# A change to a kernel

A Trainium2 kernel in raw Bass. Each change is traced through the code before it is run; then its result is given, and at the end why.

## The inputs

From the reference program:

~~~python
D_MODEL = 1024
BATCH = 1
SEQ = 1024
DEPTH = 1
DEC_BATCH = 8
DEC_SEQ = 16
PAST_LEN = 256
CHUNK = 64
HEAD_DIM = 64
D_MIX = D_MODEL
D_FOX = D_MIX // 4
H_FOX = D_FOX // HEAD_DIM
D_BAND = D_MIX // 4
H_BAND = D_BAND // HEAD_DIM
D_LRU = D_MIX // 2
LRU_BLOCKS = 8
LRU_BW = D_LRU // LRU_BLOCKS
LRU_CONV = 4
RGLRU_C = 8.0
BAND_PREV = 8
BAND_LEN = (BAND_PREV + 1) * CHUNK
BAND_KEEP = BAND_PREV * CHUNK
REL_CLIP = 128
N_REL = REL_CLIP + CHUNK
D_FF = 3 * D_MODEL
FFN_CONV = 3
FOX_QBLOCK = 128
RMS_EPS = 1e-6
NEG_INF = -1e30
ATTN_SCALE = HEAD_DIM ** -0.5
SPLIT_SIZES = (D_FOX, D_FOX, D_FOX, H_FOX, D_LRU, D_LRU, D_BAND, D_BAND, D_BAND)
N_IN = 3 * D_FOX + H_FOX + 2 * D_LRU + 3 * D_BAND
kernel_name = 'hybrid_streaming_encoder_step'
~~~

The reference program's inputs, by name, type and shape:

~~~text
x_prompt: float32 [1, 1024, 1024]
x_sample: float32 [8, 16, 1024]
cache_fox_k: float32 [1, 8, 256, 4, 64]
cache_fox_v: float32 [1, 8, 256, 4, 64]
cache_fox_logf: float32 [1, 8, 256, 4]
cache_band_k: float32 [1, 8, 256, 4, 64]
cache_band_v: float32 [1, 8, 256, 4, 64]
state_lru_h: float32 [1, 8, 512]
state_lru_conv: float32 [1, 8, 3, 512]
state_ffn_conv: float32 [1, 8, 2, 3072]
norm_g: float32 [1, 4, 1024]
w_in: float32 [1, 1024, 2564]
b_forget: float32 [1, 4]
lru_conv_w: float32 [1, 4, 512]
lru_conv_b: float32 [1, 512]
lru_wa: float32 [1, 8, 64, 64]
lru_ba: float32 [1, 512]
lru_wx: float32 [1, 8, 64, 64]
lru_bx: float32 [1, 512]
lru_lambda: float32 [1, 512]
rel_bias: float32 [1, 4, 192]
w_out: float32 [1, 1024, 1024]
w_up: float32 [1, 1024, 6144]
ffn_conv_w: float32 [1, 3, 3072]
ffn_conv_b: float32 [1, 3072]
w_down: float32 [1, 3072, 1024]
~~~

## The kernel

This version passes the check below. Parts that the changes do not touch are left out, as marked.

~~~python
from contextlib import ExitStack
import concourse.bass as bass
from concourse import mybir
F32 = mybir.dt.float32
F32R = mybir.dt.float32r
BF16 = mybir.dt.bfloat16
ALU = mybir.AluOpType
ACT = mybir.ActivationFunctionType
AX = mybir.AxisListType
P = 128
D = 1024
KD = D // P
SEQ = 1024
NPT = SEQ // P
NS, TS = 8, 16
T = SEQ + NS * TS
NT = T // P
CW = T // 3
PAST = 256
CHUNK, HD = 64, 64
H = 4
DH = H * HD
DL = 512
LT = DL // P
LCONV, FCONV = 4, 3
DFF = 3072
FT = DFF // P
FG = 2
NG = FT // FG
NREL = 192
BANDW = 640
EPS = 1e-6
QS = -(HD ** -0.5)
BIG = 1e30
START = 3e38
SK = PAST + TS
LH = LCONV - 1
LPAD = LH + SEQ + NS * (LH + TS)
LW = LPAD - LH
FH = FCONV - 1
FPAD = FH + SEQ + NS * (FH + TS)
FW = FPAD - FH
C_FQ, C_FK, C_FV, C_FA = 0, DH, 2 * DH, 3 * DH
C_X = 3 * DH + H
C_Y = C_X + DL
C_BQ = C_Y + DL
C_BK, C_BV = C_BQ + DH, C_BQ + 2 * DH
UNITS = [("x", C_X), ("x", C_X + 256), ("y", C_Y), ("y", C_Y + 256), ("fk", C_FK), ("fv", C_FV),
         ("bk", C_BK), ("bv", C_BV), ("fq", C_FQ), ("bq", C_BQ)]
KV = ("fk", "fv", "bk", "bv")
NU = len(UNITS)
MIX_OF_X = [0, 1, 6, 7]
def projection_outputs():
    outs = []
    for u, (kind, _) in enumerate(UNITS):
        first = {"x": 2 * u, "y": 2 * (u - 2)}.get(kind, 0)
        outs += [(kind, u, first + c) for c in range(3 if kind in KV else 2)]
    for j, after in enumerate(GATES_AFTER):
        at = outs.index(after) + 1
        outs[at:at] = [("gate_r", None, j), ("gate_i", None, j)]
    at = outs.index(("bv", 7, 2)) + 1
    outs[at:at] = [("fa", None, 0)]
    return outs
GATES_AFTER = [("y", 2, 1), ("fk", 4, 0), ("fv", 5, 1), ("bk", 6, 1)]
OUTS = projection_outputs()
NO = len(OUTS)
KV_OUTS = [n for n, out in enumerate(OUTS) if out[0] in KV]
def last_output(u):
    return max(n for n, o in enumerate(OUTS) if o[1] == u)
def attention_steps():
    fox = [("pf", h, i) for i in range(NPT) for h in range(H)]
    band = [("pb", h, i) for i in range(NPT) for h in range(H)]
    pairs = range(NS // 2)
    def with_keys(steps):
        n = len(steps) - 2 * len(pairs)
        mixed = [x for p in pairs for x in (("kt", p), steps[n + 2 * p], steps[n + 2 * p + 1])]
        return steps[:n] + mixed
    turns = {k: [(k, c) for c in range(3)] for k in ("kf", "kb")}
    return (turns["kf"] + fox[:20] + turns["kb"] + with_keys(fox[20:]) + [("sf", p) for p in pairs] + with_keys(band[:16]) + [("sb", p) for p in pairs]
            + band[16:])
STEPS = attention_steps()
NSTEP = len(STEPS)
REAL = [n for n, st in enumerate(STEPS) if st[0][0] != "k"]
COUNT = {n: r for r, n in enumerate(REAL)}
NREAL = len(REAL)
KEY_TURNS = [n for n, st in enumerate(STEPS) if st[0] == "kt"]
FIRST = {kind: min(n for n in REAL if STEPS[n][0] == kind) for kind in ("pf", "sf", "pb", "sb")}
LAST = {kind: max(n for n in REAL if STEPS[n][0] == kind) for kind in ("pf", "sf", "pb", "sb")}
REL_FILL_AT, SAMPLE_TABLES_AT, BAND_TABLES_AT = 9, 13, FIRST["sf"] - 12
OUT_SPLITS = [LAST["sb"] + 4 + 2 * q for q in range(6)]
def key_blocks(step):
    if step[0] == "pf":
        return 0, step[2] + 1
    first = max(0, step[2] - 4)
    return first, step[2] - first + 1
def stage_stores():
    lots = []
    for kind in KV:
        for tg in range(3):
# ... lines 100 to 111 left out
            lots.append(lot)
    return lots
STORES = stage_stores()
def stores_until(slot, s):
    return sum(len(STORES[q]) for q in range(s + 1) if q % 2 == slot)
def bank_of(q):
    return (6 + q) % 8
class Chain:
    def __init__(self, eng, sem):
        self.eng, self.sem, self.base, self.n = eng, sem, 0, 0
    def __call__(self, ins):
        self.n += 1
        ins.then_inc(self.sem, 1)
        self.eng.wait_ge(self.sem, self.base + self.n)
def encoder_step(nc, i, o):
    with ExitStack() as ctx:
        def sb(name, shape, dt=F32, stack=ctx):
            return stack.enter_context(nc.sbuf_tensor(name, shape, dt))
        def sem(name):
            return ctx.enter_context(nc.semaphore(name))
# ... lines 132 to 137 left out
        stat = sb("stat", [P, 320])
# ... lines 139 to 166 left out
        raw = sb("raw", [P, 2, 1024])
# ... lines 168 to 191 left out
            probs = sb("probs", [P, 2, 1024], F32, s)
# ... lines 193 to 204 left out
        fa_rows = probs_t[0:H, :, :].rearrange("p a b -> p (a b)")[:, 0:T]
        cum_rows = probs[0:H, 0, 0:SEQ]
        one_rows = probs[0:H, 1, 0:SEQ]
        rel_rows = k_rows[:, 0:6, :].rearrange("p a b -> p (a b)").rearrange("p (h c) -> p h c", h=H)
        state_rows = probs_t[:, 1, 512:1024]
        PS = ctx.enter_context(nc.psum_tensor("PS", [P, 8, 512], F32))
        x1_dram = nc.dram_tensor("x1_scratch", [T, D], F32, kind="Internal").ap()
        cum_dram = nc.dram_tensor("cum_scratch", [H, SEQ], F32, kind="Internal").ap()
        rel_dram = nc.dram_tensor("rel_scratch", [P, H * 384], F32, kind="Internal")
        kv_dram = {k + "_scr": nc.dram_tensor(k + "_scratch", [T, DH], F32, kind="Internal").ap() for k in ("bk", "bv")}
# ... lines 215 to 225 left out
        w_down = i["w_down"][0]
        def rows_of(p_ap, s_ap, t):
            return p_ap[t * P:(t + 1) * P, :] if t < NPT else s_ap
        def tile_rows(ap, t0, n):
            return ap[t0 * P:(t0 + n) * P, :].rearrange("(c p) d -> p c d", p=P)
        def lru_const(k, j):
            return chan[:, 0, k * LT + j:k * LT + j + 1]
        lam = chan[:, 0, 7 * LT:8 * LT]
        h0 = chan[:, 0, 32:64].rearrange("p (b j) -> p b j", j=LT)
        lru_hist = chan[:, 2, 0:96].rearrange("p (b k j) -> p b k j", k=LH, j=LT)
        ffn_const = chan[:, 1, 0:96]
        ffn_hist = chan[:, 3:6, :].rearrange("p s c -> p (s c)").rearrange("p (b k j) -> p b k j", k=FH, j=FT)
        SS0, RM0, RR0 = 0, 9, 18
        SP4 = 28
        EPSC = 32
        RMIN, RSUM, RINV = 40, 42, 44
        SS1, SS2, SS3 = 48, 57, 66
        BF_ = 76
        BLK = 80
        TMP = 88
        chan_loaded = sem("chan_loaded")
        chan_turned = sem("chan_turned")
        chan_ready = sem("chan_ready")
        gain_loaded = sem("gain_loaded")
        gain2_loaded = sem("gain2_loaded")
        gain3_loaded = sem("gain3_loaded")
        consts_ready = sem("consts_ready")
        pool_step = sem("pool_step")
        act_step = sem("act_step")
        dve_step = sem("dve_step")
        x_loaded = [sem(f"x_loaded{k}") for k in range(3)]
# ... lines 257 to 305 left out
        scores_used = sem("scores_used")
        exp_ready = sem("exp_ready")
        probs_ready = sem("probs_ready")
        probs_turned = sem("probs_turned")
        probs_t_ready = sem("probs_t_ready")
        att_out = sem("att_out")
        att_out_used = sem("att_out_used")
        res_loaded = sem("res_loaded")
        mixed = sem("mixed")
        mix_sq = sem("mix_sq")
        x1_ready = sem("x1_ready")
# ... lines 317 to 332 left out
        added = sem("added")
        x1_loaded = sem("x1_loaded")
        f_sq = sem("f_sq")
        f_normed = sem("f_normed")
        y_final = sem("y_final")
        ffn_turned = sem("ffn_turned")
        ffn_rows_ready = sem("ffn_rows_ready")
        stored = sem("stored")
        R_OUT = 2 * NU
        R_FFN = R_OUT + 8
        ZERO_AT = 6
        MIX_AHEAD = 3
        FIRST_SPLITS = (2, 3)
        def mixed_banks(t):
            return 6 if t % 2 == 0 else 2
        def turned_x(t):
            b0 = 6 - 2 * (t % 2)
            return PS[:, b0:b0 + 2, :].rearrange("p b (k c) -> p (b k) c", c=P)
        block = ctx.enter_context(nc.Block())
        @block.sync
        def _(sp):
            for t in range(3):
                sp.dma_start(x_in[:, t, :], rows_of(xp, xs, t)).then_inc(x_loaded[t], 16)
                if t == 0:
                    sp.dma_start(gains[:, 0, :], i["norm_g"][0, 0:1, :].to_broadcast([P, D]))\
                      .then_inc(gain_loaded, 16)
            def load_half(r, dst, src):
                if r >= 2:
                    sp.wait_ge(w_lo_ready, r - 1)
                sp.dma_start(dst, src).then_inc(raw_loaded[r % 2], 16)
            def load_in(r):
                c0 = UNITS[r // 2][1]
                k0 = 4 * (r % 2)
                load_half(r, raw[:, r % 2, :].rearrange("p (k c) -> p k c", k=4),
                          w_in[k0 * P:(k0 + 4) * P, c0:c0 + 256].rearrange("(k p) c -> p k c", p=P))
            load_in(0)
            load_in(1)
            for t in range(3, NT):
                sp.wait_ge(y_ready, t - 2)
                sp.dma_start(x_in[:, t % 3, :], rows_of(xp, xs, t)).then_inc(x_loaded[t % 3], 16)
            for r in range(2, 2 * NU):
                load_in(r)
                if r == 4:
                    sp.dma_start(fa_raw[:, :, :], w_in[:, C_FA:C_FA + H].rearrange("(k p) c -> p k c", p=P))\
                      .then_inc(fa_loaded, 16)
            for q in range(8):
                r = R_OUT + q
                h, k0 = q // 4, 2 * (q % 4)
                load_half(r, raw[:, r % 2, :].rearrange("p (k c) -> p k c", k=2),
                          w_out[k0 * P:(k0 + 2) * P, h * 512:(h + 1) * 512].rearrange("(k p) c -> p k c", p=P))
            sp.wait_ge(y_ready, NT)
            for g in range(2):
                sp.dma_start(gains[:, g, :], i["norm_g"][0, 1 + g:2 + g, :].to_broadcast([P, D]))\
                  .then_inc(gain2_loaded, 16)
            def load_group_half(g, r0, k):
                sp.wait_ge(w_lo_ready, r0 + k - 1)
                if k < 2 * FG:
                    sp.dma_start(raw[:, k % 2, :].rearrange("p (k c) -> p k c", k=KD),
                                 w_up[:, bass.ds(g * (FG * P) + (k % 2 * DFF + k // 2 * P), P)]
                                 .rearrange("(k p) c -> p k c", p=P)).then_inc(raw_loaded[k % 2], 16)
                else:
                    sp.dma_start(raw[:, k % 2, :], w_down[bass.ds(g * (FG * P) + (k - 2 * FG) * P, P), :])\
                      .then_inc(raw_loaded[k % 2], 16)
            for k in range(2):
                load_group_half(0, R_FFN, k)
            for t in range(NT):
                if t == 0:
                    sp.wait_ge(att_out_used, NREAL)
                else:
                    sp.wait_ge(x1_ready, t)
                sp.dma_start(x_res[:, :], rows_of(xp, xs, t)).then_inc(res_loaded, 16)
            for k in range(2, 6):
                load_group_half(0, R_FFN, k)
            with sp.Fori(1, NG) as g:
                for k in range(6):
                    load_group_half(g, g * 6 + R_FFN, k)
            sp.wait_ge(y2_ready, NT)
            sp.dma_start(gains[:, 0, :], i["norm_g"][0, 3:4, :].to_broadcast([P, D])).then_inc(gain3_loaded, 16)
            sp.wait_ge(x1_stored, 16 * NT)
            sp.wait_ge(val_done, FT)
            sp.dma_start(x1_back[:, :, :], x1_dram.rearrange("(c p) d -> p c d", p=P)).then_inc(x1_loaded, 16)
            for t in range(NT):
                sp.wait_ge(y_final, t + 1)
                sp.dma_start(rows_of(yp, ys, t), f_acc[:, t, :]).then_inc(y_stored, 16)
            sp.wait_ge(y_stored, 16 * NT)
        @block.gpsimd
        def _(pool):
# ... lines 420 to 439 left out
            for slot, row, src in loads:
                pool.dma_start(chan_rows[row:row + src.shape[0], slot, :], src).then_inc(chan_loaded, 16)
            assert len(loads) == 12
            step(pool.memset(gate_w[:, :, :, :], 0.0))
# ... lines 444 to 466 left out
            pool.affine_select(out=upper[:, :], in_=upper[:, :], compare_op=ALU.is_ge, fill=0.0, base=0,
                               pattern=[[1, SK]], channel_multiplier=-1).then_inc(att_tables, 1)
            blk = stat[:, BLK:BLK + NS]
            step(pool.memset(blk, 1.0))
# ... lines 471 to 507 left out
            pool.dma_start(k_rows[:, :, :], tile_rows(kv_dram["bk_scr"], 0, NT)).then_inc(k_loaded, 16)
            pool.dma_start(band_bias[:, :, BANDW - 256:], skewed).then_inc(rel_skewed, 16)
            for b2 in range(2):
                for h in range(H):
                    src = bass.AP(rel_dram, 127 + h * 384, [[pitch - 1, TS], [1, P + TS]])
                    row = 64 * b2 + TS * h
                    pool.dma_start(band_bias_s[row:row + TS, P:SK], src).then_inc(rel_skewed, 16)
            def load_cache_k(name):
                src = i[name][0].rearrange("b (k p) h d -> p b k (h d)", p=P)
                for half, dst in enumerate((cache_k_low, cache_k_high)):
                    pool.dma_start(dst[:, :, :, :], src[:, 4 * half:4 * half + 4]).then_inc(cache_k_loaded, 16)
            def load_cache_v(name):
                src = i[name][0].rearrange("b (k p) h d -> p b k (h d)", p=P)
                for half in range(2):
                    pool.dma_start(cache_v[:, 4 * half:4 * half + 4, :, :], src[:, 4 * half:4 * half + 4])\
                        .then_inc(cache_v_loaded, 16)
# ... lines 524 to 527 left out
            load_cache_k("cache_band_k")
            pool.wait_ge(att_out, COUNT[LAST["sf"]] + 1)
            load_cache_v("cache_band_v")
            for t in range(NT):
# ... lines 532 to 546 left out
        def _(act):
            step = Chain(act, act_step)
            def norm_hi(t):
                act.wait_ge(x_turned, t + 1)
                act.activation(act_hi[:, :, t * P:(t + 1) * P], turned_x(t), ACT.Copy).then_inc(hi_ready, 1)
            def split_hi(r, dst):
                act.wait_ge(raw_loaded[r % 2], 16 * (r // 2 + 1))
                act.activation(dst, raw[:, r % 2, :], ACT.Copy).then_inc(w_hi_ready, 1)
            def split_unit_half(u, half):
                split_hi(2 * u + half, w_hi[:, u % 3, half * 1024:(half + 1) * 1024])
            for t in range(NT):
# ... lines 558 to 562 left out
                act.activation(stat[:, RM0 + t:RM0 + t + 1], stat[:, SS0 + t:SS0 + t + 1], ACT.Sqrt,
                               scale=1.0 / D, bias=stat[:, EPSC:EPSC + 1]).then_inc(rms_ready, 1)
                if t >= 1:
                    norm_hi(t - 1)
# ... lines 567 to 569 left out
            def split_unit(u):
                if u >= 3:
                    act.wait_ge(out_done, last_output(u - 3) + 1)
                for half in range(2):
                    split_unit_half(u, half)
# ... lines 575 to 579 left out
            for n, (kind, u, j) in enumerate(OUTS):
# ... lines 581 to 598 left out
                elif kind in ("gate_r", "gate_i"):
# ... lines 600 to 605 left out
                    act.activation((gate_r, gate_i)[g][:, :].rearrange("p (b c) -> p b c", b=3),
                                   banks[:, :, 0:LW // 3], ACT.Sigmoid, bias=lru_const(5 + g, j)).then_inc(out_used, 1)
                    if g:
                        act.wait_ge(out_used, n + 1)
# ... lines 610 to 619 left out
                elif kind in ("fq", "bq"):
                    act.wait_ge(conv_ready, LT)
                    act.wait_ge(out_done, n + 1)
                    act.activation(mix[:, (0 if kind == "fq" else 6) + j, :].rearrange("p (b c) -> p b c", b=3),
                                   banks[:, :, 0:CW], ACT.Copy, scale=QS).then_inc(out_used, 1)
                    if kind == "fq" and j == 0:
                        act.wait_ge(state_turned, 1)
                        act.activation(state_rows[0:36, :], PS[0:36, 7, :], ACT.Copy).then_inc(rows_ready, 1)
                        act.wait_ge(fa_arg_ready, 1)
                        act.activation(stat[:, TMP + 72:TMP + 108], stat[:, TMP + 36:TMP + 72], ACT.Exp, scale=-1.0)\
                           .then_inc(fa_exp_ready, 1)
                elif kind == "fa":
                    act.wait_ge(lru_done, LT)
                    act.wait_ge(out_done, n + 1)
                    act.activation(fa_rows.rearrange("p (b c) -> p b c", b=3), banks[0:H, :, 0:CW], ACT.Copy)\
                       .then_inc(out_used, 1)
                if u is not None and n == last_output(u) and u + 3 < NU:
                    split_unit(u + 3)
            def widths(n):
                st = STEPS[n]
                return SK if st[0][0] == "s" else P * key_blocks(st)[1]
            def turned_back(r):
                n = REAL[r]
                act.wait_ge(probs_turned, r + 1)
                if r >= 2:
                    act.wait_ge(att_out, r - 1)
                if r == 1:
                    act.wait_ge(stored, 16 * 6)
                w = 3 * P if STEPS[n][0][0] == "s" else widths(n)
                act.activation(probs_t[:, r % 2, 0:w], PS[:, 4:6, :].rearrange("p b c -> p (b c)")[:, 0:w], ACT.Copy)\
                   .then_inc(probs_t_ready, 1)
            def out_split(q):
                if q == 0:
                    act.wait_ge(att_out, COUNT[LAST["sb"]] + 1)
                split_hi(R_OUT + q, w_hi[:, q // 2, (q % 2) * 1024:(q % 2 + 1) * 1024])
            for r, n in enumerate(REAL):
                act.wait_ge(scores_used, n + 1)
                act.activation(probs[:, r % 2, 0:widths(n)], probs[:, r % 2, 0:widths(n)], ACT.Exp, scale=-1.0,
                               bias=stat[:, RMIN + r % 2:RMIN + r % 2 + 1],
                               accum_out=stat[:, RSUM + r % 2:RSUM + r % 2 + 1]).then_inc(exp_ready, 1)
                if r >= 1:
                    turned_back(r - 1)
                if n in OUT_SPLITS:
                    out_split(OUT_SPLITS.index(n))
            turned_back(NREAL - 1)
            act.wait_ge(att_out_used, NREAL)
            def mix_hi(t):
                act.activation(act_hi[:, :, t * P:(t + 1) * P], mix[:, :, t * P:(t + 1) * P], ACT.Copy)\
                   .then_inc(hi_ready, 1)
            mix_hi(0)
            for q in (6, 7):
                split_hi(R_OUT + q, wx_hi[:, (q - 6) * 1024:(q - 5) * 1024])
            for t in range(1, MIX_AHEAD):
                mix_hi(t)
            def split_group_half(q, k):
                act.wait_ge(raw_loaded[k % 2], q)
                act.activation(w_hi[:, k // 2, (k % 2) * 1024:(k % 2 + 1) * 1024], raw[:, k % 2, :], ACT.Copy)\
                   .then_inc(w_hi_ready, 1)
            def landed(g, k):
                return (g * 3 + (R_FFN // 2 + k // 2 + 1)) * 16
            def h2_half(t):
                act.wait_ge(y2_turned, t + 1)
                act.activation(act_hi[:, :, t * P:(t + 1) * P],
                               PS[:, 4:6, :].rearrange("p b (k c) -> p (b k) c", c=P), ACT.Copy).then_inc(h2_hi, 1)
            for t in range(NT):
# ... lines 685 to 691 left out
                if t >= 1:
                    act.wait_ge(x1_stored, 16 * t)
                    act.wait_ge(y2_ready, t)
                act.wait_ge(mixed, t + 1)
                step(act.activation(x1[:, :], PS[:, s0:s0 + 2, :].rearrange("p b c -> p (b c)"), ACT.Square,
                                    accum_out=stat[:, SS1 + t:SS1 + t + 1]))
                act.activation(stat[:, SS1 + t:SS1 + t + 1], stat[:, SS1 + t:SS1 + t + 1], ACT.Sqrt, scale=1.0 / D,
                               bias=stat[:, EPSC:EPSC + 1]).then_inc(mix_sq, 1)
                if t >= 1:
                    h2_half(t - 1)
                act.wait_ge(x1_ready, t + 1)
                step(act.activation(y2[:, :], x1[:, :], ACT.Square, accum_out=stat[:, SS2 + t:SS2 + t + 1]))
                act.activation(stat[:, SS2 + t:SS2 + t + 1], stat[:, SS2 + t:SS2 + t + 1], ACT.Sqrt, scale=1.0 / D,
                               bias=stat[:, EPSC:EPSC + 1]).then_inc(x1_sq, 1)
            h2_half(NT - 1)
            for k in range(2, 6):
                split_group_half(landed(0, k), k)
            act.wait_ge(x1_stored, 16 * NT)
            def ffn_tile(j, c):
                if c:
                    act.wait_ge(f_lo_ready, j)
                act.wait_ge(gate_done, j + 1)
                act.activation(gate_pad[:, FH:FH + 2 * CW].rearrange("p (b c) -> p b c", b=2), PS[:, 0:2, 0:CW],
                               ACT.Copy)
                act.activation(gate_pad[:, FH + 2 * CW:FH + SEQ], PS[:, 2, 0:SEQ - 2 * CW], ACT.Copy)
                act.activation(gate_pad[:, FH + SEQ:].rearrange("p (b c) -> p b c", b=NS)[:, :, FH:],
                               PS[:, 2, SEQ - 2 * CW:CW].rearrange("p (b c) -> p b c", b=NS), ACT.Copy)\
                   .then_inc(gate_evac, 1)
                act.wait_ge(fconv_ready, j + 1)
                act.activation(gate_conv[:, :], gate_conv[:, :], ACT.Gelu_apprx_tanh).then_inc(gelu_ready, 1)
            def ffn_hi(j, c):
                act.wait_ge(f_ready, j + 1)
                act.activation(f_hi[:, c, :], gate_pad[:, FH:FH + T], ACT.Copy).then_inc(f_hi_ready, 1)
            def ffn_group(g, more):
                for c in range(FG):
                    ffn_tile(g * FG + c, c)
                    ffn_hi(g * FG + c, c)
                    if more:
                        act.wait_ge(val_done, g * FG + (c + 1))
                        for half in range(2):
                            split_group_half(landed(g + 1, 2 * c + half), 2 * c + half)
                if more:
                    act.wait_ge(down_done, g * 18 + 18)
                    for k in range(4, 6):
                        split_group_half(landed(g + 1, k), k)
# ... lines 737 to 739 left out
            def state_rows_out(c):
                act.wait_ge(ffn_turned, c + 1)
                act.activation(ffn_rows[:, c * 512:(c + 1) * 512], PS[0:18, bank_of(8 + c), :], ACT.Copy)\
                   .then_inc(ffn_rows_ready, 1)
            for t in range(NT):
# ... lines 745 to 750 left out
                act.activation(stat[:, SS3 + t:SS3 + t + 1], stat[:, SS3 + t:SS3 + t + 1], ACT.Sqrt, scale=1.0 / D,
                               bias=stat[:, EPSC:EPSC + 1]).then_inc(f_sq, 1)
        @block.vector
        def _(dve):
            step = Chain(dve, dve_step)
            def subtract(out, a, hi):
                return dve.tensor_tensor(out, a, hi.bitcast(F32), ALU.subtract)
            def softplus_of_minus(out, z, e, n, tmp):
                q, q2, s = (stat[:, tmp + k * n:tmp + (k + 1) * n] for k in range(3))
                step(dve.tensor_scalar(q, e, 2.0, None, ALU.add))
                step(dve.reciprocal(q, q))
                step(dve.tensor_tensor(q, q, e, ALU.mult))
                step(dve.tensor_tensor(q2, q, q, ALU.mult))
                step(dve.tensor_scalar(s, q2, 1.0 / 17, None, ALU.mult))
                for k in (15, 13, 11, 9, 7, 5, 3):
                    step(dve.scalar_tensor_tensor(s, s, 1.0 / k, q2, ALU.add, ALU.mult))
                step(dve.scalar_tensor_tensor(s, s, 1.0, q, ALU.add, ALU.mult))
                step(dve.tensor_scalar(q, z, -1.0, 0.0, ALU.mult, ALU.max))
                return dve.scalar_tensor_tensor(out, s, 2.0, q, ALU.mult, ALU.add)
            def norm_lo(t):
                dve.wait_ge(hi_ready, t + 1)
                cols = slice(t * P, (t + 1) * P)
                subtract(act_lo[:, :, cols], turned_x(t), act_hi[:, :, cols]).then_inc(lo_ready, 1)
            def split_lo(r, hi, lo):
                dve.wait_ge(w_hi_ready, r + 1)
                subtract(lo, raw[:, r % 2, :], hi).then_inc(w_lo_ready, 1)
            def split_unit_half(u, half):
                cols = slice(half * 1024, (half + 1) * 1024)
                split_lo(2 * u + half, w_hi[:, u % 3, cols], w_lo[:, u % 3, cols])
# ... lines 780 to 793 left out
            def split_unit(u):
                for half in range(2):
                    split_unit_half(u, half)
# ... lines 797 to 845 left out
            step(softplus_of_minus(stat[:, SP4:SP4 + LT], lam, stat[:, TMP + LT:TMP + 2 * LT], LT, TMP + 2 * LT))
            dve.tensor_scalar(stat[:, SP4:SP4 + LT], stat[:, SP4:SP4 + LT], 4.0, None, ALU.mult).then_inc(lam_ready, 1)
            lru_conv(0)
            split_unit(3)
# ... lines 850 to 872 left out
            def spread_queries(tile0):
                for h in range(H):
                    t, rows = h // 2, slice(64 * (h % 2), 64 * (h % 2) + 64)
                    last = dve.tensor_copy(q_blocks[rows, :, t, TS * h:TS * (h + 1)],
                                           mix[rows, tile0 + t, SEQ:T].rearrange("p (b c) -> p b c", b=NS))
                last.then_inc(q_blocks_ready, 1)
# ... lines 879 to 897 left out
            def fill_rel():
                dve.wait_ge(rel_loaded, 16)
                dve.memset(rel_rows[:, :, 127 + NREL:384], 0.0)
                dve.tensor_copy(rel_rows[:, :, 0:127], rel_rows[:, :, 127:128].to_broadcast([P, H, 127]))\
                   .then_inc(rel_filled, 1)
            def band_tables():
                dve.wait_ge(rel_skewed, 16 * (1 + 2 * H))
                step(dve.tensor_scalar(band_bias[:, :, BANDW - 256:], band_bias[:, :, BANDW - 256:], -1.0, None,
                                       ALU.mult))
                step(dve.tensor_copy(band_bias[:, :, 0:BANDW - 256],
                                     band_bias[:, :, BANDW - 256:BANDW - 255].to_broadcast([P, H, BANDW - 256])))
                dve.memset(band_bias[0:64, :, BANDW - CHUNK:], BIG)
                dve.memset(band_bias[64:P, :, 0:CHUNK], BIG)
                step(dve.tensor_scalar(band_bias_s[:, P:SK], band_bias_s[:, P:SK], -1.0, None, ALU.mult))
                step(dve.tensor_copy(band_bias_s[:, 0:P], band_bias_s[:, P:P + 1].to_broadcast([P, P])))
            def take_scores(n):
                st, s = STEPS[n], n % 2
                src = PS[:, 2 * s:2 * s + 2, :].rearrange("p b c -> p (b c)")
                dve.wait_ge(scores_ready, n + 1)
                if st[0] == "kt":
                    dve.tensor_copy(kt_s[:, 2 * st[1]:2 * st[1] + 2, :, :].rearrange("p b t c -> p (b t c)"), src)\
                        .then_inc(scores_used, 1)
                    return
                if st[0][0] == "k":
                    kt = kt_f if st[0] == "kf" else kt_b
                    if st[1] < 2:
                        ins = dve.tensor_copy(kt[:, st[1], 0:SEQ], src)
                    else:
                        ins = dve.tensor_copy(kt[:, :, SEQ:T], src[:, 0:2 * P].rearrange("p (t c) -> p t c", t=2))
                    ins.then_inc(scores_used, 1)
                    return
                r = COUNT[n]
                if r == 0:
                    dve.wait_ge(cum_loaded, 16)
                if st[0] == "sf":
                    w, bias = SK, fox_mask_s[:, :]
                elif st[0] == "sb":
                    w, bias = SK, band_bias_s[:, :]
                elif st[0] == "pf":
                    w = P * key_blocks(st)[1]
                    bias = cum_b[:, st[1], 0:w]
                else:
                    w = P * key_blocks(st)[1]
                    bias = band_bias[:, st[1], BANDW - w:BANDW]
                if r >= 2:
                    dve.wait_ge(probs_turned, r - 1)
                dve.tensor_tensor_reduce(out=probs[:, r % 2, 0:w], in0=src[:, 0:w], in1=bias, scale=1.0, scalar=START,
                                         op0=ALU.add, op1=ALU.min,
                                         accum_out=stat[:, RMIN + r % 2:RMIN + r % 2 + 1]).then_inc(scores_used, 1)
            def normalise(r):
                st, s = STEPS[REAL[r]], r % 2
                inv = stat[:, RINV + s:RINV + s + 1]
                if st[0][0] == "s":
                    step(dve.memset(probs[:, s, 512:512 + P], 0.0))
                dve.wait_ge(exp_ready, r + 1)
                step(dve.reciprocal(inv, stat[:, RSUM + s:RSUM + s + 1]))
                if st[0][0] == "s":
                    for b2 in range(2):
                        rows, c0 = slice(64 * b2, 64 * b2 + 64), 512 + TS * (2 * st[1] + b2)
                        dve.tensor_scalar(probs[rows, s, c0:c0 + TS], probs[rows, s, PAST:SK],
                                          stat[rows, RINV + s:RINV + s + 1], None, ALU.mult)
                    w = PAST
                else:
                    w = P * key_blocks(st)[1]
                dve.tensor_scalar(probs[:, s, 0:w], probs[:, s, 0:w], inv, None, ALU.mult).then_inc(probs_ready, 1)
            def take_output(r):
                st, bank = STEPS[REAL[r]], 6 + r % 2
                dve.wait_ge(att_out, r + 1)
                if st[0][0] == "s":
                    tile0 = 0 if st[0] == "sf" else 6
                    for h in range(H):
                        t, rows = h // 2, slice(64 * (h % 2), 64 * (h % 2) + 64)
                        c0 = SEQ + 2 * TS * st[1]
                        last = dve.tensor_copy(
                            mix[rows, tile0 + t, c0:c0 + 2 * TS].rearrange("p (b c) -> p b c", b=2),
                            PS[rows, bank, 128 * t:128 * t + 128].rearrange("p (b c) -> p b c", b=2)
                            [:, :, TS * h:TS * (h + 1)])
                    last.then_inc(att_out_used, 1)
                else:
                    h, q = st[1], st[2]
                    rows = slice(64 * (h % 2), 64 * (h % 2) + 64)
                    dve.tensor_copy(mix[rows, (0 if st[0] == "pf" else 6) + h // 2, q * P:(q + 1) * P],
                                    PS[rows, bank, 0:P]).then_inc(att_out_used, 1)
            take_scores(0)
            for n in range(NSTEP):
                if n in COUNT:
                    normalise(COUNT[n])
                if n + 1 < NSTEP:
                    take_scores(n + 1)
                if n in COUNT and COUNT[n] >= 1:
                    take_output(COUNT[n] - 1)
                if n == REL_FILL_AT:
                    fill_rel()
                if n == SAMPLE_TABLES_AT:
                    sample_tables()
                if n == BAND_TABLES_AT:
                    band_tables()
                if n == FIRST["pb"] + 2:
                    spread_queries(6)
                if n in OUT_SPLITS:
                    q = OUT_SPLITS.index(n)
                    cols = slice((q % 2) * 1024, (q % 2 + 1) * 1024)
                    split_lo(R_OUT + q, w_hi[:, q // 2, cols], w_lo[:, q // 2, cols])
            take_output(NREAL - 1)
            def mix_lo(t):
                cols = slice(t * P, (t + 1) * P)
                dve.wait_ge(hi_ready, NT + t + 1)
                subtract(act_lo[:, :, cols], mix[:, :, cols], act_hi[:, :, cols]).then_inc(lo_ready, 1)
# ... lines 1006 to 1012 left out
            def split_group_half(r, k):
                cols = slice((k % 2) * 1024, (k % 2 + 1) * 1024)
                dve.wait_ge(w_hi_ready, r + 1)
                subtract(w_lo[:, k // 2, cols], raw[:, k % 2, :], w_hi[:, k // 2, cols]).then_inc(w_lo_ready, 1)
            def h2_lo_half(t):
                cols = slice(t * P, (t + 1) * P)
                dve.wait_ge(h2_hi, t + 1)
                subtract(act_lo[:, :, cols], PS[:, 4:6, :].rearrange("p b (k c) -> p (b k) c", c=P), act_hi[:, :, cols])\
                    .then_inc(h2_lo, 1)
# ... lines 1022 to 1079 left out
            def add_output(g, q):
                dve.wait_ge(down_done, g * 18 + (q + 1))
                acc = f_acc[:, q // 2, (q % 2) * 512:(q % 2 + 1) * 512]
                dve.tensor_tensor(acc, acc, PS[:, bank_of(q), :], ALU.add).then_inc(added, 1)
            def ffn_tiles(g, more):
                for c in range(FG):
                    ffn_tile(g * FG + c, c)
                    if more:
                        for half in range(2):
                            split_group_half(g * 6 + (R_FFN + 6 + 2 * c + half), 2 * c + half)
# ... lines 1090 to 1101 left out
            def finish(t):
                dve.wait_ge(f_sq, t + 1)
                inv = stat[:, SS3 + t:SS3 + t + 1]
                step(dve.reciprocal(inv, inv))
                dve.scalar_tensor_tensor(f_acc[:, t, :], f_acc[:, t, :], inv, gains[:, 0, :],
                                         ALU.mult, ALU.mult).then_inc(f_normed, 1)
# ... lines 1108 to 1115 left out
        def _(pe):
            bank_cols = lambda b, w: PS[:, b, 0:w]
            def turn(out, in_, rows=P):
                return pe.transpose(out, in_, ident[0:rows, 0:rows])
            acts = (act_hi, act_lo)
            def channels_out(banks, w, width=P, chunks=range(3)):
                for n, (wp, ap) in enumerate(((0, 0), (0, 1), (1, 0))):
                    for k in range(KD):
                        for c in chunks:
                            last = pe.matmul(PS[0:width, banks + c, 0:CW], w(wp, k),
                                             acts[ap][:, k, c * CW:(c + 1) * CW],
                                             start=(n == 0 and k == 0), stop=(n == 2 and k == KD - 1))
                return last
            pe.wait_ge(consts_ready, 2)
            def turn_x(t):
                pe.wait_ge(y_ready, t + 1)
                if t >= 2:
                    pe.wait_ge(lo_ready, t - 1)
                for k in range(KD):
                    last = turn(turned_x(t)[:, k, :], y_in[:, t % 2, k * P:(k + 1) * P])
                last.then_inc(x_turned, 1)
            def first_output(j, c, last):
                pe.wait_ge(w_lo_ready, 2)
                pe.wait_ge(lo_ready, 3 * (c + 1))
                w0 = [w[:, 0, :].rearrange("p (k c) -> p k c", k=KD) for w in (w_hi, w_lo)]
                ins = channels_out(3 * j, lambda part, k: w0[part][:, k, j * P:(j + 1) * P], chunks=[c])
                if last:
                    ins.then_inc(out_done, 1)
# ... lines 1144 to 1164 left out
            for n, (kind, u, j) in enumerate(OUTS):
# ... lines 1166 to 1194 left out
                if (kind, j) == ("fq", 0):
                    pe.wait_ge(out_used, OUTS.index(("fa", None, 0)) + 1)
                    for t in range(NT):
                        last = turn(PS[:, 6, t * H:(t + 1) * H], fa_rows[:, t * P:(t + 1) * P], H)
# ... lines 1199 to 1202 left out
                if (kind, j) == ("fq", 1):
# ... lines 1204 to 1207 left out
                    last.then_inc(logf_turned, 1)
            def scores(n):
                st, s = STEPS[n], n % 2
                if n >= 2:
                    pe.wait_ge(scores_used, n - 1)
                if STEPS[n] in (("kf", 0), ("kb", 0)):
                    pe.wait_ge(k_loaded, 32 if st[0] == "kf" else 48)
                if n == KEY_TURNS[0]:
                    pe.wait_ge(cache_k_loaded, 32)
# ... lines 1217 to 1235 left out
                elif st[0][0] == "p":
                    h, q = st[1], st[2]
                    rows, t = slice(64 * (h % 2), 64 * (h % 2) + 64), h // 2
                    kt, tile = (kt_f, t) if st[0] == "pf" else (kt_b, 6 + t)
                    k0, nk = key_blocks(st)
                    for b in range((nk + 3) // 4):
                        n_b = min(4, nk - 4 * b)
                        c0 = (k0 + 4 * b) * P
                        diag = st[0] == "pf" and b == (nk - 1) // 4
                        last = pe.matmul(PS[:, 2 * s + b, 0:n_b * P], mix[rows, tile, q * P:(q + 1) * P],
                                         kt[rows, t, c0:c0 + n_b * P], start=True, stop=not diag)
                        if diag:
                            last = pe.matmul(PS[:, 2 * s + b, (n_b - 1) * P:n_b * P], ident_b[:, :], cmask_b[:, :],
                                             start=False, stop=True)
                else:
                    kt = kt_f if st[0] == "sf" else kt_b
                    for b2 in range(2):
                        b = 2 * st[1] + b2
                        out = PS[64 * b2:64 * b2 + 64, 2 * s, :]
                        fox = st[0] == "sf"
                        for t in range(2):
                            last = pe.matmul(out[:, 0:PAST], q_blocks[:, b, t, :], kt_s[:, b, t, :],
                                             start=t == 0, stop=(t == 1 and not fox))
                        if fox:
                            pe.matmul(out[:, 0:PAST], logf_rows[:, 2 * b, :], upper[:, 0:PAST], start=False, stop=False)
                            last = pe.matmul(out[:, P:PAST], logf_rows[:, 2 * b + 1, :], upper[:, 0:P],
                                             start=False, stop=True)
                        c0 = SEQ + TS * b
                        for t in range(2):
                            last = pe.matmul(out[:, PAST:SK], q_blocks[:, b, t, :], kt[:, t, c0:c0 + TS],
                                             start=t == 0, stop=(t == 1 and not fox))
                        if fox:
                            pe.matmul(out[:, PAST:SK], logf_rows[:, 2 * b, :], upper[:, PAST:SK], start=False, stop=False)
                            pe.matmul(out[:, PAST:SK], logf_rows[:, 2 * b + 1, :], upper[:, P:P + TS],
                                      start=False, stop=False)
                            last = pe.matmul(out[:, PAST:SK], logf_new[:, b, :], upper[:, TS * b:TS * (b + 1)],
                                             start=False, stop=True)
                last.then_inc(scores_ready, 1)
            def turn_probs(r):
                st, s = STEPS[REAL[r]], r % 2
                pe.wait_ge(probs_ready, r + 1)
                if r >= 1:
                    pe.wait_ge(probs_t_ready, r)
                blocks = (0, P, 512) if st[0][0] == "s" else [P * b for b in range(key_blocks(st)[1])]
                for b, c0 in enumerate(blocks):
                    last = turn(PS[:, 4 + b // 4, (b % 4) * P:(b % 4 + 1) * P], probs[:, s, c0:c0 + P])
                last.then_inc(probs_turned, 1)
            def values(r):
                n = REAL[r]
                st, s = STEPS[n], r % 2
                if n == FIRST["sf"]:
                    pe.wait_ge(cache_v_loaded, 32)
                if r == 0:
                    pe.wait_ge(v_loaded[0], 16)
                if st[0] == "pf" and st[2] == 2:
                    pe.wait_ge(v_loaded[1], 32)
                if n == FIRST["pb"]:
                    pe.wait_ge(band_v_loaded, 16)
                if n == FIRST["sb"]:
                    pe.wait_ge(cache_v_loaded, 64)
                pe.wait_ge(probs_t_ready, r + 1)
                if r >= 2:
                    pe.wait_ge(att_out_used, r - 1)
                if st[0][0] == "p":
                    h = st[1]
                    v = v_f if st[0] == "pf" else v_b
                    k0, nk = key_blocks(st)
                    for b in range(nk):
                        last = pe.matmul(PS[64 * (h % 2):64 * (h % 2) + 64, 6 + s, 0:P],
                                         v[:, k0 + b, HD * h:HD * (h + 1)], probs_t[:, s, b * P:(b + 1) * P],
                                         start=b == 0, stop=b == nk - 1)
                else:
                    v = v_f if st[0] == "sf" else v_b
                    for t in range(2):
                        for b2 in range(2):
                            b = 2 * st[1] + b2
                            out = PS[:, 6 + s, (2 * t + b2) * 64:(2 * t + b2 + 1) * 64]
                            for k in range(3):
                                vals = cache_v[:, b, k, t * P:(t + 1) * P] if k < 2 else v[:, NPT, t * P:(t + 1) * P]
                                last = pe.matmul(out, vals, probs_t[:, s, k * P + 64 * b2:k * P + 64 * b2 + 64],
                                                 start=k == 0, stop=k == 2)
                last.then_inc(att_out, 1)
            pe.wait_ge(out_used, NO)
            pe.wait_ge(cum_ready, 1)
            scores(0)
            scores(1)
            for n in range(NSTEP):
                if n + 2 < NSTEP:
                    scores(n + 2)
                if n in COUNT:
                    r = COUNT[n]
                    if r >= 1:
                        values(r - 1)
                    turn_probs(r)
            values(NREAL - 1)
            def turn_y2(t):
                pe.wait_ge(y2_ready, t + 1)
                if t >= 1:
                    pe.wait_ge(h2_lo, t)
                for k in range(KD):
                    last = turn(PS[:, 4 + k // 4, (k % 4) * P:(k % 4 + 1) * P], y2[:, k * P:(k + 1) * P])
                last.then_inc(y2_turned, 1)
            def wout_tile(part, h, k):
                q = 2 * h + k // 4
                w = (w_hi, w_lo)[part][:, q, :] if q < 3 else (wx_hi, wx_lo)[part][:, :]
                return w[:, (k % 4) * 512:(k % 4 + 1) * 512]
            pe.wait_ge(att_out_used, NREAL)
            pe.wait_ge(w_lo_ready, R_OUT + 4)
            for t in range(NT):
# ... lines 1345 to 1347 left out
                for h in range(2):
                    if t == 0 and h == 1:
                        pe.wait_ge(w_lo_ready, R_OUT + 8)
                    for m, (ap, wp) in enumerate(((0, 0), (0, 1), (1, 0))):
                        for k in range(KD):
                            last = pe.matmul(PS[:, mixed_banks(t) + h, :], acts[ap][:, k, t * P:(t + 1) * P],
                                             wout_tile(wp, h, k), start=(m == 0 and k == 0),
                                             stop=(m == 2 and k == KD - 1))
                    if t == NT - 1 and h == 0:
                        last.then_inc(low_half_mixed, 1)
                last.then_inc(mixed, 1)
                if t >= 1:
                    turn_y2(t - 1)
            def up_product(c, half, chunks):
                w = [x[:, c, half * 1024:(half + 1) * 1024].rearrange("p (k c) -> p k c", k=KD) for x in (w_hi, w_lo)]
                return channels_out(3 * half, lambda part, k: w[part][:, k, :], chunks=chunks)
# ... lines 1364 to 1373 left out
            def down(g, q, ks):
                t, cols = q // 2, slice((q % 2) * 512, (q % 2 + 1) * 512)
                for k in ks:
                    for m, (fp, wp) in enumerate(((0, 0), (0, 1), (1, 0))):
                        w = (w_hi, w_lo)[wp][:, 2, :].rearrange("p (k c) -> p k c", k=FG)[:, k, cols]
                        last = pe.matmul(PS[:, bank_of(q), :], (f_hi, f_lo)[fp][:, k, t * P:(t + 1) * P], w,
                                         start=(k == 0 and m == 0), stop=(k == FG - 1 and m == 2))
                if ks[-1] == FG - 1:
                    last.then_inc(down_done, 1)
            def turn_states(c):
                pe.wait_ge(added, NG * 18 + (c + 1))
                for k in range(4):
                    last = turn(PS[0:18, bank_of(8 + c), k * P:(k + 1) * P], ffn_state[:, 4 * c + k, :])
                last.then_inc(ffn_turned, 1)
# ... lines 1388 to 1422 left out
_NAMES = ["x_prompt", "x_sample", "cache_fox_k", "cache_fox_v", "cache_fox_logf", "cache_band_k", "cache_band_v",
# ... lines 1424 to 1426 left out
_KEEP = CHUNK * 8
_OUTPUTS = [("y_prompt", (1, SEQ, D)), ("y_sample", (NS, TS, D)),
# ... lines 1429 to 1436 left out
def kernel(**inputs):
# ... lines 1438 to 1442 left out
    for name in _NAMES:
        a = np.ascontiguousarray(inputs[name])
        arrays[f"in_{name}"] = a
        ins[name] = nc.dram_tensor(f"in_{name}", a.shape, mybir.dt.from_np(a.dtype), kind="ExternalInput").ap()
    for name, shape in _OUTPUTS:
        outs[name] = nc.dram_tensor(f"out_{name}", shape, F32, kind="ExternalOutput").ap()
# ... lines 1449 to 1452 left out
~~~

## The check

Each version is built for the chip and then run in the instruction-level simulator with its race detector on. The run must end, and the outputs must be finite and agree with the reference within bounds. A version can fail by a data race, a semaphore race, a deadlock, NaN or inf, wrong values, a read of memory that it has not written, or a refusal by the build. The simulator fills memory that was never written with NaN and refuses most reads of bytes that still belong to an earlier tile. The race detector takes semaphore waits and drains, with what follows from them, as order. Queue order serves between TensorE's matmuls and transposes, except in the row-tile case below; on another engine it does not order a compute instruction's write after an earlier compute instruction's read, whatever the distance. It also counts as data races, when nothing orders them, two engines on one PSUM bank and 32-partition quadrant, reads included; two matmuls from different row tiles of one tiling mode into one bank and quadrant; and two Pool instructions in which different Q7 cores both read or both write the same 16 partitions, the cores being counted from each operand's start partition. A wait on an engine's compute instruction covers its earlier compute instructions. Most reads of SBUF or PSUM bytes last written under another tensor's name are refused, padding included.

## Change 1, to the kernel above

~~~diff
--- before.py
+++ after.py
@@ -71,12 +71,12 @@
     fox = [("pf", h, i) for i in range(NPT) for h in range(H)]
     band = [("pb", h, i) for i in range(NPT) for h in range(H)]
     pairs = range(NS // 2)
-    def with_keys(steps):
-        n = len(steps) - 2 * len(pairs)
-        mixed = [x for p in pairs for x in (("kt", p), steps[n + 2 * p], steps[n + 2 * p + 1])]
-        return steps[:n] + mixed
-    turns = {k: [(k, c) for c in range(3)] for k in ("kf", "kb")}
-    return (turns["kf"] + fox[:20] + turns["kb"] + with_keys(fox[20:]) + [("sf", p) for p in pairs] + with_keys(band[:16]) + [("sb", p) for p in pairs]
+    def with_turns(turns, steps):
+        mixed = [x for p, turn in enumerate(turns) for x in (turn, steps[2 * p], steps[2 * p + 1])]
+        return mixed + steps[2 * len(turns):]
+    cached = [("kt", p) for p in pairs]
+    fox_turns, band_turns = ([(k, c) for c in range(3)] for k in ("kf", "kb"))
+    return (fox_turns + fox[:18] + with_turns(band_turns + cached, fox[18:]) + [("sf", p) for p in pairs] + band[:8] + with_turns(cached, band[8:16]) + [("sb", p) for p in pairs]
             + band[16:])
 STEPS = attention_steps()
 NSTEP = len(STEPS)
@@ -238,7 +238,7 @@
         SS0, RM0, RR0 = 0, 9, 18
         SP4 = 28
         EPSC = 32
-        RMIN, RSUM, RINV = 40, 42, 44
+        RMIN, RSUM, RINV = 34, 38, 42
         SS1, SS2, SS3 = 48, 57, 66
         BF_ = 76
         BLK = 80
@@ -345,6 +345,10 @@
         FIRST_SPLITS = (2, 3)
         def mixed_banks(t):
             return 6 if t % 2 == 0 else 2
+        def probs_of(r):
+            if STEPS[REAL[r]][0] == "pf":
+                return raw[:, 0, 0:1024] if r % 3 == 2 else probs[:, r % 3, :]
+            return probs[:, :, :].rearrange("p a b -> p (a b)")[:, BANDW * (r % 3):BANDW * (r % 3 + 1)]
         def turned_x(t):
             b0 = 6 - 2 * (t % 2)
             return PS[:, b0:b0 + 2, :].rearrange("p b (k c) -> p (b k) c", c=P)
@@ -378,6 +382,8 @@
             for q in range(8):
                 r = R_OUT + q
                 h, k0 = q // 4, 2 * (q % 4)
+                if q == 0:
+                    sp.wait_ge(probs_turned, COUNT[LAST["pf"]] + 1)
                 load_half(r, raw[:, r % 2, :].rearrange("p (k c) -> p k c", k=2),
                           w_out[k0 * P:(k0 + 2) * P, h * 512:(h + 1) * 512].rearrange("(k p) c -> p k c", p=P))
             sp.wait_ge(y_ready, NT)
@@ -654,13 +660,14 @@
                 split_hi(R_OUT + q, w_hi[:, q // 2, (q % 2) * 1024:(q % 2 + 1) * 1024])
             for r, n in enumerate(REAL):
                 act.wait_ge(scores_used, n + 1)
-                act.activation(probs[:, r % 2, 0:widths(n)], probs[:, r % 2, 0:widths(n)], ACT.Exp, scale=-1.0,
-                               bias=stat[:, RMIN + r % 2:RMIN + r % 2 + 1],
-                               accum_out=stat[:, RSUM + r % 2:RSUM + r % 2 + 1]).then_inc(exp_ready, 1)
-                if r >= 1:
-                    turned_back(r - 1)
+                p_r = probs_of(r)[:, 0:widths(n)]
+                act.activation(p_r, p_r, ACT.Exp, scale=-1.0, bias=stat[:, RMIN + r % 4:RMIN + r % 4 + 1],
+                               accum_out=stat[:, RSUM + r % 4:RSUM + r % 4 + 1]).then_inc(exp_ready, 1)
+                if r >= 2:
+                    turned_back(r - 2)
                 if n in OUT_SPLITS:
                     out_split(OUT_SPLITS.index(n))
+            turned_back(NREAL - 2)
             turned_back(NREAL - 1)
             act.wait_ge(att_out_used, NREAL)
             def mix_hi(t):
@@ -939,27 +946,28 @@
                 else:
                     w = P * key_blocks(st)[1]
                     bias = band_bias[:, st[1], BANDW - w:BANDW]
-                if r >= 2:
-                    dve.wait_ge(probs_turned, r - 1)
-                dve.tensor_tensor_reduce(out=probs[:, r % 2, 0:w], in0=src[:, 0:w], in1=bias, scale=1.0, scalar=START,
+                before = 1 if COUNT[FIRST["sf"]] <= r < COUNT[FIRST["sf"]] + 2 else 2
+                if r > before:
+                    dve.wait_ge(probs_turned, r - before)
+                dve.tensor_tensor_reduce(out=probs_of(r)[:, 0:w], in0=src[:, 0:w], in1=bias, scale=1.0, scalar=START,
                                          op0=ALU.add, op1=ALU.min,
-                                         accum_out=stat[:, RMIN + r % 2:RMIN + r % 2 + 1]).then_inc(scores_used, 1)
+                                         accum_out=stat[:, RMIN + r % 4:RMIN + r % 4 + 1]).then_inc(scores_used, 1)
             def normalise(r):
-                st, s = STEPS[REAL[r]], r % 2
+                st, s, p_r = STEPS[REAL[r]], r % 2, probs_of(r)
                 inv = stat[:, RINV + s:RINV + s + 1]
                 if st[0][0] == "s":
-                    step(dve.memset(probs[:, s, 512:512 + P], 0.0))
+                    step(dve.memset(p_r[:, 512:512 + P], 0.0))
                 dve.wait_ge(exp_ready, r + 1)
-                step(dve.reciprocal(inv, stat[:, RSUM + s:RSUM + s + 1]))
+                step(dve.reciprocal(inv, stat[:, RSUM + r % 4:RSUM + r % 4 + 1]))
                 if st[0][0] == "s":
                     for b2 in range(2):
                         rows, c0 = slice(64 * b2, 64 * b2 + 64), 512 + TS * (2 * st[1] + b2)
-                        dve.tensor_scalar(probs[rows, s, c0:c0 + TS], probs[rows, s, PAST:SK],
+                        dve.tensor_scalar(p_r[rows, c0:c0 + TS], p_r[rows, PAST:SK],
                                           stat[rows, RINV + s:RINV + s + 1], None, ALU.mult)
                     w = PAST
                 else:
                     w = P * key_blocks(st)[1]
-                dve.tensor_scalar(probs[:, s, 0:w], probs[:, s, 0:w], inv, None, ALU.mult).then_inc(probs_ready, 1)
+                dve.tensor_scalar(p_r[:, 0:w], p_r[:, 0:w], inv, None, ALU.mult).then_inc(probs_ready, 1)
             def take_output(r):
                 st, bank = STEPS[REAL[r]], 6 + r % 2
                 dve.wait_ge(att_out, r + 1)
@@ -979,11 +987,12 @@
                     dve.tensor_copy(mix[rows, (0 if st[0] == "pf" else 6) + h // 2, q * P:(q + 1) * P],
                                     PS[rows, bank, 0:P]).then_inc(att_out_used, 1)
             take_scores(0)
+            take_scores(1)
             for n in range(NSTEP):
                 if n in COUNT:
                     normalise(COUNT[n])
-                if n + 1 < NSTEP:
-                    take_scores(n + 1)
+                if n + 2 < NSTEP:
+                    take_scores(n + 2)
                 if n in COUNT and COUNT[n] >= 1:
                     take_output(COUNT[n] - 1)
                 if n == REL_FILL_AT:
@@ -1272,13 +1281,13 @@
                                              start=False, stop=True)
                 last.then_inc(scores_ready, 1)
             def turn_probs(r):
-                st, s = STEPS[REAL[r]], r % 2
+                st = STEPS[REAL[r]]
                 pe.wait_ge(probs_ready, r + 1)
                 if r >= 1:
                     pe.wait_ge(probs_t_ready, r)
                 blocks = (0, P, 512) if st[0][0] == "s" else [P * b for b in range(key_blocks(st)[1])]
                 for b, c0 in enumerate(blocks):
-                    last = turn(PS[:, 4 + b // 4, (b % 4) * P:(b % 4 + 1) * P], probs[:, s, c0:c0 + P])
+                    last = turn(PS[:, 4 + b // 4, (b % 4) * P:(b % 4 + 1) * P], probs_of(r)[:, c0:c0 + P])
                 last.then_inc(probs_turned, 1)
             def values(r):
                 n = REAL[r]
@@ -1319,9 +1328,10 @@
             pe.wait_ge(cum_ready, 1)
             scores(0)
             scores(1)
+            scores(2)
             for n in range(NSTEP):
-                if n + 2 < NSTEP:
-                    scores(n + 2)
+                if n + 3 < NSTEP:
+                    scores(n + 3)
                 if n in COUNT:
                     r = COUNT[n]
                     if r >= 1:
~~~

### Trace

1. Hunks in order.
 - Step list: `kb` and `kt` turns are now spread through fox steps 18..31 and band steps 8..15.
 - `stat` columns: RMIN 34, RSUM 38, RINV 42.
 - New `probs_of(r)`: fox uses `probs` 0, `probs` 1 or `raw[:, 0]` by r % 3; all other kinds use flat `probs` in 640-column thirds.
 - SP: before w_out half 0, waits on `probs_turned`.
 - ACT: exp uses `probs_of` and r % 4 columns; `turned_back` lags by two.
 - DVE: `take_scores` runs two steps ahead, with a new `before` wait; `normalise` uses `probs_of`.
 - PE: `turn_probs` reads `probs_of`; scores run three steps ahead.

2. Step list by hand. There are 8*4 = 32 fox steps. n=0..2 is kf and n=3..20 is fox 0..17. Then seven turns, each followed by two steps: kb0 at 21, kb1 at 24, kb2 at 27, kt at 30, 33, 36, 39, using fox 18..31 exactly. Fox 30 and 31 are n=40 and 41. sf is 42..45, band 0..7 is 46..53, kt is 54, 57, 60, 63, sb is 66..69, the rest is 70..85. The kt positions match the old list; only kb moved. Real counts: pf r=0..31, sf r=32..35.

3. `stat` columns: RMIN 34..37, RSUM 38..41, RINV 42..43. Printed neighbours are EPSC 32 and SS1 48, and SP4 is 28..31. No printed use collides. Reuse at r+4 comes only after `take_scores` has waited for turns through r+1, well past the reciprocal of r.

4. Does `raw[:, 0]` still hold weights when r=2 (n=5) writes it? The last w_in half in slot 0 is r=18. ACT reads it, then DVE's `split_lo` waits `w_hi_ready` and increments `w_lo_ready`. Some PE waits for unit 9 lie in left-out lines 1166 to 1194, but PE waits `out_used, NO` before any scores. A missing wait there would already have spoiled the projection of the passing version. The bytes keep the name `raw`. On the far side, `sp.wait_ge(probs_turned, COUNT[LAST["pf"]] + 1)` is 32, so half 20 lands after every fox turn. The last raw user is r=29. Closed.

5. Does the deeper run-ahead deadlock? PE `scores(2)` needs `scores_used` 1, given by `take_scores(0)`. In PE iteration r, `values(r-1)` needs `probs_t_ready` r, given by `turned_back(r-1)`, which follows exp(r+1). That needs the take of r+1, which DVE issues one iteration earlier and which waits only for `probs_turned` r-1. With a key turn between reals, the take of r+1 falls in DVE iteration n after `normalise(r)`, waiting for turns already issued. The cycle does not form. At n=73 `out_split(0)` needs values for n=69, long past. Some pool waits for the key loads are left out (471 to 507, 524 to 527), so they are not judged.

6. PSUM. `scores(n)` waits `scores_used` n-1, so the two bank pairs are free as before. `turn_probs(r)` waits `probs_t_ready` r before banks 4 and 5 are rewritten. Closed by those two lines.

7. Slot reuse in steady state. For fox, r and r-3 share a slot. `before` = 2 gives `probs_turned` ≥ r-2, so turns 0..r-3 are finished. At r=3 the wait is 1, which is turn 0. For thirds, 640*3 = 1920 ≤ 2048, and a sample step uses columns up to 640. Both regimes hold internally.

8. The seam between layouts. r=30 is in `probs[:, 0, :]`, flat 0..1023. r=31 has 31 % 3 = 1, so it is in `probs[:, 1, :]`, flat 1024..2047, with width 8 blocks = 1024. r=32 has 32 % 3 = 2, so it is flat 1280..1919, and its take writes 1280..1551. That lies inside r=31's row. Is turn 31 finished first? `before` = 1 gives `dve.wait_ge(probs_turned, 31)`: turns 0..30 only. DVE also issues that take (n=42) in iteration n=40, before `normalise(31)` in iteration 41. So r=31 is still live.

9. Does the overwrite race with exp(31)? PE's turn 30 waits `probs_t_ready` 30, given by `turned_back(29)`, which ACT issues after exp(31). The wait covers earlier ACT work, so the take is ordered after exp(31). That particular pair is ordered.

10. Now the next pair. After the take at n=42, `scores_used` reaches 43, and ACT may run exp(32): it reads and writes flat 1280..1551 after `act.wait_ge(scores_used, n + 1)`. ACT's preceding work is `turned_back(29)`, needing only `probs_turned` 30. Meanwhile DVE goes to `normalise(31)`, whose waits are `exp_ready` 32 (satisfied by exp(31)) and its own reciprocal chain. It then runs `dve.tensor_scalar(p_r[:, 0:w], p_r[:, 0:w], inv, ...)` over flat 1024..2047. Does anything order this against exp(32)? exp(32) does not wait for `probs_ready` 32, and `normalise(31)` does not wait for `exp_ready` 33. Both engines write columns 1280..1551 with no semaphore between them. As the Trainium skill states, engines run in parallel and are ordered only by semaphores, so this is an unordered write against write on SBUF.

11. The values are lost too. Columns 256..527 of r=31 hold sample scores when turned, so the last fox block would be wrong even in a lucky order.

12. The rest of the seam. r=33 takes flat 0..639 and conflicts with r=30; its wait of 32 covers turns 0..31. r=34 takes 640..1279, conflicting with 30 and 31, and waits 32. Both are fine. Only r=32 is short by one, and waiting for turn 31 there would precede the `normalise` that feeds it.

13. Operand legality: flat slices of SBUF with partition dim first, fp32, and transposes of 128-column blocks. Nothing here gives the build cause to refuse.

14. Weighing. The seam fault holds on every schedule: no semaphore path joins `normalise(31)` and exp(32) on shared bytes. Wrong values would follow only at the final comparison, so the race detector should meet it first. No deadlock appears in the printed lines. The forecast is a data race on `probs`.

Verdict before the run: it fails with a data race (chance of passing: 3 in 100).

### Result

The version failed with a data race.

~~~text
RaceCondition: Single-core race (core 0)
READ(probs) without proper synchronization with prior op WRITE(probs) which is Activation instruction #157, but this READ is only synchronized with Activation instructions through #156.
Prior Instruction I-796 : ACT Activation wait:S[scores_used]>=43 out=[dt.float32@probs_set+1280:[[2048, 128], [1, 272]], dt.float32@stat_set+38:[[320, 128], [1, 1]]] in=[dt.float32@probs_set+1280:[[2048, 128], [1, 272]], dt.float32@stat_set+34:[[320, 128], [1, 1]], -1, 0] func=ActivationFunctionType.Exp  update:S[exp_ready]++1
Current Instruction I-1954 : DVE TensorScalarPtr wait:S[dve_step]>=125 out=[dt.float32@probs_set+1024:[[2048, 128], [1, 1024]]] in=[dt.float32@probs_set+1024:[[2048, 128], [1, 1024]], dt.float32@stat_set+43:[[320, 128], [1, 1]]] op0=AluOpType.mult reverse0=False op1=AluOpType.bypass reverse1=False apply_transpose=False is_tensor_scalar_addr=False is_scalar_tensor_tensor=False is_tensor_tensor_scan=False negate_second_output=False  update:S[probs_ready]++1
~~~

## Trying a fix

Steps 8 and 10 found this: Activation I-796 is exp(32) on flat `probs` 1280..1551; DVE I-1954 is `normalise(31)` on 1024..2047. Step 32 needs bytes disjoint from 30 and 31. `raw[:, 0]` supplies them; a longer wait would deadlock. The w_out load must then outwait turn 32.

~~~diff
--- before.py
+++ after.py
@@ -347,5 +347,5 @@
             return 6 if t % 2 == 0 else 2
         def probs_of(r):
-            if STEPS[REAL[r]][0] == "pf":
+            if r <= COUNT[FIRST["sf"]]:
                 return raw[:, 0, 0:1024] if r % 3 == 2 else probs[:, r % 3, :]
             return probs[:, :, :].rearrange("p a b -> p (a b)")[:, BANDW * (r % 3):BANDW * (r % 3 + 1)]
@@ -384,5 +384,5 @@
                 h, k0 = q // 4, 2 * (q % 4)
                 if q == 0:
-                    sp.wait_ge(probs_turned, COUNT[LAST["pf"]] + 1)
+                    sp.wait_ge(probs_turned, COUNT[FIRST["sf"]] + 1)
                 load_half(r, raw[:, r % 2, :].rearrange("p (k c) -> p k c", k=2),
                           w_out[k0 * P:(k0 + 2) * P, h * 512:(h + 1) * 512].rearrange("(k p) c -> p k c", p=P))
~~~

Step 32 shares `raw[:, 0]` only with step 29, turned before its take. Steps 33, 34 and 35 return to the thirds; their waits of 32, 32 and 33 cover turns 30 and 31. The SP wait of 33 protects `raw` until turn 32 and is reached long before `out_split(0)`. A sample row needs 640 of 1024 columns. The remaining risk is a fault in the band part that the first race hid, likely at a left-out pool wait. Chance of passing: 86 in 100.

The patched version passed the check.

The pass confirms that `raw[:, 0]` clears the seam; the patched version was not run on a chip. The patch cures the fault. Its cost is that w_out half 0, and every load that SP issues after it, waits for one more turn. "Step 32 needs bytes disjoint from 30 and 31" is too strict: its wait already covered turn 30, so columns 0..1023 were open to that take too, though step 33's slot at 0..639 would then have had to move. "only with step 29" is false: 2, 5 and on to 29 use that row. The later SP wait was not tested alone.

## Why change 1 failed

Engines are ordered only by semaphores, as the Trainium skill's architecture page says. The kernel before the change kept two fixed rows, and each take waited for `probs_turned` r-1, so the row's last user, r-2, was already turned.

A chip would be harmed too: the take itself overwrites r=31's probabilities before they are scaled and turned, by the code's own order.

The trace in hindsight. Steps 8 and 10 decided it. Step 2, "only kb moved": fox 18..21 shift by one step too. Step 5, "waits only for `probs_turned` r-1": for the takes of r=32 and r=33, `before` is 1, so they wait for 31 and 32, and every take also waits for `scores_ready`. Step 10, "needing only `probs_turned` 30": `turned_back(29)` also waits for `att_out` 28. Step 11, "hold sample scores when turned": turn 31 waits for `probs_t_ready` 31, given by `turned_back(30)`, which ACT issues after exp(32), so by then exp(32) has been applied to those columns. None of these changes the finding. Step 4 leaned on left-out PE lines, and step 5 left the Pool loads open; the simulator pass of the patched version, which keeps both, raised no complaint there. The wrong values of step 11 follow from the code but were not run.

To carry over. When a rotating buffer changes its slot size between phases, map the last slots of the old phase and the first of the new one to flat columns, and check that each early write waits for every old user it overlaps, including one not yet normalised.
